# A change to a kernel

A Trainium2 kernel in raw Bass. Each change is traced through the code before it is run; then its result is given, and at the end why.

## The inputs

From the reference program:

~~~python
D_MODEL = 1024
BATCH = 1
SEQ = 512
DEPTH = 2
CHUNK = 64
N_MIXERS = 2
EPS = 1e-6
A_HEADS = 16
A_KV_HEADS = 4
A_GROUP = A_HEADS // A_KV_HEADS
A_HEAD_DIM = 64
A_WINDOW = 128
A_WIN_CHUNKS = A_WINDOW // CHUNK
A_BAND = A_WIN_CHUNKS * CHUNK
A_QKV_DIM = (A_HEADS + 2 * A_KV_HEADS) * A_HEAD_DIM
REL_BUCKETS = 32
REL_MAX_DIST = 128
B_HEADS = 4
B_KEY_DIM = D_MODEL // 2
B_VAL_DIM = D_MODEL
B_HK = B_KEY_DIM // B_HEADS
B_HV = B_VAL_DIM // B_HEADS
B_GATE_RANK = 16
B_GATE_NORM = 16.0
B_IN_DIM = 2 * B_KEY_DIM + 2 * B_VAL_DIM + B_GATE_RANK
D_FF = 2816
CONV_W = 3
N_A_LAYERS = (DEPTH + 1) // 2
N_B_LAYERS = DEPTH // 2
NEG = -1e30
kernel_name = "hybrid_swa_sink_gla_convffn"
_drawn_inputs = setup_inputs
def setup_inputs(seed: int = 0) -> dict:
    key = jax.random.key(seed)
    ks = jax.random.split(key, 20)
    f32 = jnp.float32
    nrm = lambda k, shape, scale: jax.random.normal(k, shape, f32) * scale
    return {
        "x": nrm(ks[0], (BATCH, SEQ, D_MODEL), 1.0),
        "mix_norm": 1.0 + nrm(ks[1], (DEPTH, D_MODEL), 0.05),
        "ffn_norm": 1.0 + nrm(ks[2], (DEPTH, D_MODEL), 0.05),
        "final_norm": 1.0 + nrm(ks[3], (D_MODEL,), 0.05),
        "rel_bias": nrm(ks[4], (REL_BUCKETS, A_HEADS), 0.5),
        "a_w_qkv": nrm(ks[5], (N_A_LAYERS, D_MODEL, A_QKV_DIM), D_MODEL ** -0.5),
        "a_sinks": nrm(ks[6], (N_A_LAYERS, A_HEADS), 0.5),
        "a_w_o": nrm(ks[7], (N_A_LAYERS, A_HEADS * A_HEAD_DIM, D_MODEL), (A_HEADS * A_HEAD_DIM) ** -0.5),
        "b_w_in": nrm(ks[8], (N_B_LAYERS, D_MODEL, B_IN_DIM), D_MODEL ** -0.5),
        "b_w_gate": nrm(ks[9], (N_B_LAYERS, B_GATE_RANK, B_KEY_DIM), B_GATE_RANK ** -0.5),
        "b_gate_bias": nrm(ks[10], (N_B_LAYERS, B_KEY_DIM), 0.1),
        "b_norm": 1.0 + nrm(ks[11], (N_B_LAYERS, B_HV), 0.05),
        "b_w_o": nrm(ks[12], (N_B_LAYERS, B_VAL_DIM, D_MODEL), B_VAL_DIM ** -0.5),
        "f_w_up": nrm(ks[13], (DEPTH, D_MODEL, 2 * D_FF), D_MODEL ** -0.5),
        "f_conv_w": nrm(ks[14], (DEPTH, CONV_W, D_FF), CONV_W ** -0.5),
        "f_conv_b": nrm(ks[15], (DEPTH, D_FF), 0.02),
        "f_w_down": nrm(ks[16], (DEPTH, D_FF, D_MODEL), D_FF ** -0.5),
    }
def setup_inputs(seed=0):
    import zlib
    import numpy as np
    out = dict(_drawn_inputs(seed))
    spreads = {}
    factors = {'a_sinks': 8.0, 'f_conv_b': 3.413}
    for name, (base, spread) in spreads.items():
        noise = np.random.default_rng([zlib.crc32(name.encode()), seed]).standard_normal(out[name].shape)
        drawn = base * np.exp(spread * noise) if base else spread * noise
        out[name] = __import__('jax').numpy.asarray(drawn.astype(out[name].dtype))
    for name, factor in factors.items():
        out[name] = (out[name] * factor).astype(out[name].dtype)
    return out
~~~

## The kernel

This version passes the check below. Parts that the changes do not touch are left out, as marked.

~~~python
from contextlib import ExitStack
import numpy as np
import concourse.bass as bass
from concourse import mybir
F32, F32R, U32 = mybir.dt.float32, mybir.dt.float32r, mybir.dt.uint32
ALU, ACT, AX = mybir.AluOpType, mybir.ActivationFunctionType, mybir.AxisListType
P = 128
T = 512
D = 1024
KT_D = D // P
FF = 2816
FT = FF // P
CHUNK = 64
# ... lines 14 to 16 left out
A_HEADS, KV, HD = 16, 4, 64
A_SCALE = HD ** -0.5
BH, HK, HV = 4, 128, 256
B_SCALE = HK ** -0.5
RANK = 16
LO = 32
GATE_NORM = 16.0
# ... lines 24 to 30 stand in the diff
B_V, B_Q, B_K, B_G, B_O = 64, 72, 76, 80, 88
UP1 = 96
UP = (UP0, UP1)
F0, PAIRS = (0, 12), (6, 5)
AL_COUNT = (0, 2 * PAIRS[0] + 1)
AL_LAYER = 2 * (PAIRS[0] + PAIRS[1]) + 2
PRODUCTS = ("Z1", "W11", "W12", "Z2", "Z4", "Z3", "W22")
ROUNDS = ((("Z1", 0), ("W11", 0), ("W12", 0), ("Z2", 0), ("Z4", 0), ("Z3", 0)),
          (("Z1", 1), ("W22", 0), ("W11", 1), ("W12", 1), ("Z2", 1), ("Z4", 1), ("Z3", 1)),
          (("Z1", 2), ("W22", 1), ("W11", 2), ("W12", 2), ("Z2", 2), ("Z4", 2), ("Z3", 2)),
          (("W11", 3), ("W22", 2), ("Z1", 3), ("Z2", 3), ("Z4", 3), ("Z3", 3), ("W12", 3), ("W22", 3)))
# ... lines 42 to 48 stand in the diff
def trunk(nc, xT, gains, w_qkv, sinks, rel_bias, w_o, w_bin, w_ga, w_gate, b_norm, w_bo, w_up, conv_w, conv_b,
          w_down0, w_down1, onehot, ident, causal, causal_pair, out, bias_rows):
    with ExitStack() as ctx:
        place_at = [-(-nc.sbuf_base // 64) * 64]
        def place(name, shape, dt=F32, at=None):
            size = 4 * int(np.prod(shape[1:]))
# ... lines 55 to 63 left out
        XH = place("XH", [P, KT_D, T], F32R)
        XL = place("XL", [P, KT_D, T], F32R)
# ... lines 66 to 68 left out
        for slot, at in enumerate((42, 50, 0, 8)):
            at = weights_at + at * KIB
            WH.append(place(f"WH{slot}", [P, D], F32R, at=at))
            WL.append(place(f"WL{slot}", [P, D], F32R, at=at + 4 * KIB))
            WRAW.append(place(f"WRAW{slot}", [P, D], at=at + 4 * KIB))
        DH, DL, DRAW = {}, {}, {}
        for slot, name in enumerate(("Z4", "Z3", "W22", "Z1", "W11", "Z2", "W12")):
# ... lines 76 to 81 left out
        GA = place("GA", [P, KT_D, P], F32R)
        ONESR = place("ONESR", [P, P], F32R)
        ONES = ONESR[:].bitcast(F32)
# ... lines 85 to 90 left out
        place_at[0] += -(-4 * (2 * PAIRS[0] * 7 * TH + 8 * TH + 2 * (T + 2)) // 64) * 64
        X = place("X", [P, KT_D, T])
        R = place("R", [P, T])
        STD = place("STD", [P, T])
        SS = place("SS", [P, T])
        Z3RAW = place("Z3RAW", [P, PAIRS[0] * P], at=place_at[0] - 8 * T)
        SQ = place("SQ", [P, 2, T])
        CV = place("CV", [P, 2, T], at=place_at[0] - 8 * T)
        CONSTS = 14
        IDENT = place("IDENT", [P, P])
        CAUSAL = place("CAUSAL", [P, P])
        CAUSAL2 = place("CAUSAL2", [P, P])
        GAIN = place("GAIN", [P, 5, KT_D])
        CONVW = place("CONVW", [P, 2, FT, 3])
# ... lines 105 to 107 left out
        EPSC = place("EPSC", [P, 1])
# ... lines 109 to 116 left out
        RMS = place("RMS", [P, 4])
# ... lines 118 to 123 left out
        half = 4 * PAIRS[0] * 7 * TH
        AH = place("AH", [P, PAIRS[0], 7, TH], F32R, at=region)
        AL = place("AL", [P, PAIRS[0], 7, TH], F32R, at=region + half)
        place_at[0] = region + 2 * half
        RW = place("RW", [P, 8, TH])
        sums_at = place_at[0] - 32 * TH
# ... lines 130 to 134 left out
        KT = place("KT", [P, KV, 2, T])
        VT = place("VT", [P, 2, T])
# ... lines 137 to 139 left out
        PB = place("PB", [P, 2, 4, P])
        PT = place("PT", [P, 2, 4, P])
        BIAS = place("BIAS", [P, KV, 4, P])
# ... lines 143 to 149 left out
        fifth_raw_a = place("FIFTH_RAW_A", [P, D], at=spare_at)
        fifth_lo_a = place("FIFTH_LO_A", [P, D], F32R, at=spare_at)
        fifth_hi_a = place("FIFTH_HI_A", [P, D], F32R, at=spare_at + 4 * D)
        place_at[0] = region
        EP = place("EP", [P, BH, T])
        EN = place("EN", [P, BH, T])
        EU = place("EU", [P, BH, T])
        VV = place("VV", [P, 4, BH * HV])
        S = place("S", [P, NCH // 2, HV])
# ... lines 159 to 163 left out
        GK = place("GK", [P, 4, T], at=y_at + 16 * T * 2)
# ... lines 165 to 169 left out
        AM = place("AM", [P, 2, 4, P])
# ... lines 171 to 173 left out
        fifth_raw_b = nc.alloc_sbuf_tensor_at("FIFTH_RAW_B", [P, D], F32, offset=vtt_at)
# ... lines 175 to 177 left out
        PS = ctx.enter_context(nc.psum_tensor("PS", [P, 8, T], F32))
# ... lines 179 to 188 left out
        sq_ready, ss_ready = sem("sq_ready"), sem("ss_ready")
        ssh_ready, ssl_ready, onesr_ready = sem("ssh_ready"), sem("ssl_ready"), sem("onesr_ready")
        gah_ready, wgr_ready = sem("gah_ready"), sem("wgr_ready")
        ms_done, std_ready, r_ready = sem("ms_done"), sem("std_ready"), sem("r_ready")
# ... lines 193 to 221 left out
        last_sq_ready = sem("last_sq_ready")
        diag_ready, r_spread = sem("diag_ready"), sem("r_spread")
        gained, pool_fin = sem("gained"), sem("pool_fin")
        fin_ready, out_written = sem("fin_ready"), sem("out_written")
# ... lines 226 to 240 left out
        def _(sp):
            def load(u, src):
                if u >= SLOTS:
                    sp.wait_ge(unit_done, u - SLOTS + 1)
                sp.dma_start(WRAW[u % SLOTS][:], src).then_inc(raw_landed[u % SLOTS], 16)
            def load_fifth(u, src):
                sp.wait_ge(hi_ready, u - SLOTS + 1)
                sp.dma_start(fifth[u][0][:], src).then_inc(raw_landed[0], 16)
            def load_all(u0, src, first, n):
                with sp.Fori(first, n - SLOTS + 1, SLOTS) as i:
                    for s in range(SLOTS):
                        sp.wait_ge(unit_done, i + (u0 + s - SLOTS + 1))
                        sp.dma_start(WRAW[s][:], src[bass.ds(i + s, 1)].rearrange("a p c -> p (a c)"))\
                          .then_inc(raw_landed[s], 16)
            def load_down(n, name):
                sp.dma_start(DRAW[name][:, 0:down_cols(n)], quarter(n, name)).then_inc(plain[name], 16)
            def load_21(n, name):
                sp.dma_start(with_sum(n, name)[:, 0:down_cols(n)], quarter(n, "W21"))\
                    .then_inc(first_half[name, n % 2], 16)
            def load_up(layer, chunk):
                u0, n = UP[layer], 4 * (2 * layer + chunk)
                first, last = 2 * F0[chunk], 2 * (F0[chunk] + 2 * PAIRS[chunk])
                load_all(u0, w_up[layer], first + (SLOTS if chunk else 0), last - SLOTS)
# ... lines 264 to 267 left out
                for j in range(last - SLOTS, last):
                    load(u0 + j, w_up[layer, j])
                sp.wait_ge(conv_ready, FT * layer + F0[chunk] + 2 * PAIRS[chunk])
                load_21(n + 1, "Z1")
                sp.wait_ge(unit_done, u0 + last)
                load_down(n, "W22")
            def load_round(n, src, next_unit):
                r = n % 4
                if r == 1:
                    sp.wait_ge(down_lo["Z1"], n + 1)
                    load_21(n + 2, "Z1")
                if r:
                    sp.wait_ge(down_done, COUNT[n - 1, "W22"])
                    load_down(n, "W22")
                if r < 3:
                    sp.wait_ge(down_done, COUNT[n, "W11"])
                    load_down(n + 1, "W11")
                    sp.wait_ge(down_done, COUNT[n, "W12"])
                    load_down(n + 1, "W12")
                if r == 0:
                    layer, chunk = n // 8, n // 4 % 2
                    sp.wait_ge(al_ready, AL_LAYER * layer + AL_COUNT[chunk] + 2 * PAIRS[chunk] + 1)
# ... lines 290 to 292 left out
                if r == 1:
                    sp.wait_ge(down_lo["Z3"], n + 1)
# ... lines 295 to 298 left out
            def load_chunk(n0, src=None, next_unit=0):
                for n in range(n0, n0 + 4):
                    load_round(n, src, next_unit)
                if src is not None:
                    sp.wait_ge(down_done, COUNT[n0 + 3, "Z3"])
                    load(next_unit + 2, src[2])
                    sp.wait_ge(down_done, COUNT[n0 + 3, "W22"])
                    load(next_unit + 3, src[3])
            sp.dma_start(WRAW[0][:, 0:D // 2], w_qkv[0, :, 0:D // 2]).then_inc(first_landed, 16)
            sp.dma_start(X[:, 0:2], xT[:, 0:2]).then_inc(x_landed[0], 16)
            sp.dma_start(WRAW[0][:, D // 2:D], w_qkv[0, :, D // 2:D]).then_inc(raw_landed[0], 16)
            sp.dma_start(X[:, 2:4], xT[:, 2:4]).then_inc(x_landed[1], 16)
            sp.dma_start(X[:, 4:6], xT[:, 4:6]).then_inc(x_landed[2], 16)
            sp.dma_start(X[:, 6:8], xT[:, 6:8]).then_inc(x_landed[3], 16)
# ... lines 313 to 326 left out
            sp.wait_ge(vtt_done, 8)
            sp.wait_ge(kd_ready, 4)
            sp.wait_ge(ku_ready, 4)
            load_fifth(B_O + 4, w_bo[4])
            for u in range(B_O + 5, UP1):
                load(u, w_bo[u - B_O])
            load_up(1, 0)
# ... lines 334 to 350 stand in the diff
            mm = nc.tensor.matmul
            def product(s, bank, hi, lo, kbs, wkb, start=True, stop=True, part_ready=None, wh=None, wl=None):
                wh, wl = wh or WH[s], wl or WL[s]
                last = None
                for n, kb in enumerate(kbs):
                    if part_ready is not None:
                        pe.wait_ge(part_ready[0], part_ready[1] + kb + 1)
                    c = (wkb + n) * P
                    for w, x in ((wh, hi), (wh, lo), (wl, hi)):
                        last = mm(PS[:, bank], w[:, c:c + P], x[:, kb],
                                  start=start and n == 0 and w is wh and x is hi,
                                  stop=stop and n == len(kbs) - 1 and w is wl)
                return last
            def unit(u, s, hi, lo, bank=None, banks=4, evacuated=None, **kw):
# ... lines 365 to 369 left out
                product(s, s if bank is None else bank, hi, lo, range(KT_D), 0, **kw).then_inc(unit_done, 1)
            def mean_square(st):
                if st == 0:
                    pe.wait_ge(ss_ready, KT_D)
                    mm(PS[:, B4], ONES, SS[:], start=True, stop=True).then_inc(ms_done, 1)
                    return
                pe.wait_ge(ssl_ready, st)
                mm(PS[:, B4], ONESR[:], SSH[:], start=True, stop=False)
                mm(PS[:, B4], ONESR[:], SSL[:], start=False, stop=True).then_inc(ms_done, 1)
# ... lines 379 to 401 left out
            def down_product(n, name, bank, start, ready=None):
                pe.wait_ge(down_lo[name], n + 1)
                x = BLOCK[name]
                for kb in range(PAIRS[n // 4 % 2]):
                    if ready is not None:
                        pe.wait_ge(al_ready, ready(kb))
                    c = slice(kb * P, (kb + 1) * P)
                    for w, act_part in ((DH[name], AH), (DH[name], AL), (DL[name], AH)):
                        last = mm(PS[:, bank, 0:TH], w[:, c], act_part[:, kb, x],
# ... lines 411 to 413 left out
                last.then_inc(down_done, 1)
# ... lines 415 to 471 left out
            mm(PS[0:A_HEADS, B5, 0:REL], RB[0:32, :], HOT[0:32, :], start=True, stop=True).then_inc(tb_done, 1)
# ... lines 473 to 483 left out
            pe.wait_ge(std_ready, 1)
            for bank, half, first in V_TILES:
                for f in range(2):
                    c = half * 2 * P + f * P
                    last = nc.tensor.transpose(PS[:, bank, c:c + P], VT[:, f, first:first + P], IDENT[:])
            last.then_inc(vt_done, 1)
            unit(5, 1, XH, XL)
            def scores(k):
# ... lines 492 to 500 left out
                for j in range(2):
                    for half in range(2):
# ... lines 503 to 505 left out
                        last = mm(PS[:, B4 + k % 2, c:c + P], q, keys[:, first:first + P], start=True, stop=True)
                last.then_inc(scores_done, 1)
            def turn_probs(k):
# ... lines 509 to 511 left out
                for i in range(4):
                    last = nc.tensor.transpose(PS[:, B6, i * P:(i + 1) * P], PB[:, k % 2, i], IDENT[:])
                last.then_inc(pt_done, 1)
            def values(k):
# ... lines 516 to 519 left out
                for j in range(2):
                    for half in range(2):
                        last = mm(PS[64 * half:64 * half + 64, B7, j * P:(j + 1) * P],
# ... lines 523 to 527 left out
            for k in range(16):
                g, p = divmod(k, 4)
                if g < 3:
# ... lines 531 to 534 left out
                    last = out_part(u, range(4 * (k % 2), 4 * (k % 2) + 4), XH, XL, k % 2 == 0, k % 2 == 1)
# ... lines 536 to 571 left out
            for kb in range(KT_D):
                pe.wait_ge(xl_ready, 2 * KT_D + kb + 1)
                for x in (XH, XL):
                    last = mm(PS[:, B5], GA[:, kb], x[:, kb], start=kb == 0 and x is XH,
                              stop=kb == KT_D - 1 and x is XL)
            last.then_inc(ga_done, 1)
            def gate_logits(t):
# ... lines 579 to 583 left out
                mm(PS[:, B6 + t % 2], GAT[:, t * P:(t + 1) * P], WGR[:], start=True, stop=True).then_inc(z_done, 1)
            def cumulate(h):
# ... lines 586 to 588 left out
                for t in range(4):
                    last = mm(PS[:, B6 + h % 2, t * P:(t + 1) * P], GK[:, t, h * HK:(h + 1) * HK], CAUSAL[:],
                              start=True, stop=True)
                last.then_inc(cum_done, 1)
            def turn_values(j):
                pe.wait_ge(unit_evac, B_V + j + 1)
                if j == 0:
                    pe.wait_ge(std_ready, 3)
# ... lines 597 to 600 left out
                for t in range(4):
                    last = nc.tensor.transpose(PS[:, B4 + j % 2, t * P:(t + 1) * P],
                                               VTT[:, j % 2, t * P:(t + 1) * P], IDENT[:])
                last.then_inc(vtt_done, 1)
# ... lines 605 to 617 left out
            def head_scores(h):
# ... lines 619 to 624 left out
                for p in range(4):
                    c = slice(p * P, (p + 1) * P)
                    mm(PS[:, B4, c], EN[:, h, c], EP[:, h, c], start=True, stop=True)
                    first, second = slice(p * P, p * P + CHUNK), slice(p * P + CHUNK, (p + 1) * P)
                    last = mm(PS[0:CHUNK, B4, second], EU[:, h, first], EP[:, h, second], start=True, stop=True)
                last.then_inc(a_done, 1)
            def head_keys(h):
                pe.wait_ge(carried, 2 * h + 1)
                for p in range(4):
                    c = slice(p * P, (p + 1) * P)
                    last = nc.tensor.transpose(PS[:, B5, c], EU[:, h, c], IDENT[:])
                last.then_inc(kut_done, 1)
            def state_updates(h):
# ... lines 638 to 640 left out
                for p in range(3):
                    mm(PS[:, B6 + p // 2, (p % 2) * HV:(p % 2 + 1) * HV], KUT[:, p],
                       VV[:, p, h * HV:(h + 1) * HV], start=True, stop=True).then_inc(u_done, 1)
            def outputs(h):
# ... lines 645 to 647 left out
                for vt in range(2):
# ... lines 649 to 651 left out
                    for p in range(4):
                        c = slice(p * P, (p + 1) * P)
                        last = mm(PS[:, 2 + vt, c], VV[:, p, v0:v0 + P], AM[:, h % 2, p], start=True, stop=p == 0)
                        if p:
                            last = mm(PS[:, 2 + vt, c], S[:, p, vt * P:(vt + 1) * P], EP[:, h, c],
                                      start=False, stop=True)
                    last.then_inc(o_done, 1)
            def head_square(h):
# ... lines 660 to 662 left out
                mm(PS[:, B4], ONES, SQ[:, 0], start=True, stop=True).then_inc(hms_done, 1)
            for h in range(BH):
# ... lines 665 to 668 left out
                unit(u, u % 4, XH, XL, bank=0, banks=2)
# ... lines 670 to 692 left out
                out_part(u, range(6, 8), YH, YL, False, True).then_inc(unit_done, 1)
            unit(B_O + 4, 0, YH, YL, wh=fifth[B_O + 4][1], wl=fifth[B_O + 4][2])
            for u in range(B_O + 5, B_O + 8):
                unit(u, u % 4, YH, YL)
            up_phase(1, 3, 0)
            down_phase(1, 0)
# ... lines 699 to 714 stand in the diff
                    pe.wait_ge(diag_ready, t + 1)
# ... lines 716 to 725 stand in the diff
            A = nc.scalar.activation
            def unit_hi(u, s, landed):
                act.wait_ge(raw_landed[s], landed)
                nc.scalar.copy(WH[s][:], WRAW[s][:]).then_inc(hi_ready, 1)
            def hi_unit(u):
                if u in fifth:
                    act.wait_ge(raw_landed[0], 16 * (u // 4) + 16)
                    nc.scalar.copy(fifth[u][1][:], fifth[u][0][:]).then_inc(hi_ready, 1)
                else:
                    unit_hi(u, u % 4, 16 * (u // 4) + 16)
            def after_wait(m):
                return slice(m, m + 1) if isinstance(m, int) else bass.ds(act.snap(m), 1)
            def x_hi(st, m):
                A(XH[:, m:m + 1, :], X[:, m:m + 1, :], ACT.Copy, scale=GAIN[:, st, m:m + 1]).then_inc(xh_ready, 1)
            def x_square(st, m):
                if KT_D * st + m >= 2:
                    act.wait_ge(ss_ready, m + (KT_D * st - 1))
                A(SQ[:, m % 2], X[:, m], ACT.Square).then_inc(sq_ready, 1)
            def x_tile(st, m, m_even=None):
                par = m % 2 if m_even is None else m_even
                if not isinstance(m, int) or KT_D * st + m >= 2:
                    act.wait_ge(ss_ready, m + (KT_D * st - 1))
                tile = after_wait(m)
                if st < 4:
                    A(XH[:, tile, :], X[:, tile, :], ACT.Copy, scale=GAIN[:, st, tile]).then_inc(xh_ready, 1)
                A(SQ[:, par:par + 1, :], X[:, tile, :], ACT.Square).then_inc(sq_ready, 1)
            def std(st):
                if st:
                    act.wait_ge(ss_ready, KT_D * (st + 1))
                    nc.scalar.copy(SSH[:], SS[:]).then_inc(ssh_ready, 1)
                act.wait_ge(ms_done, st + 1)
                A(STD[:], PS[:, B4], ACT.Sqrt, bias=EPSC[:], scale=1.0 / D).then_inc(std_ready, 1)
            def gate_conv(layer, m, par):
                act.wait_ge(unit_evac, 2 * m + (UP[layer] + 2))
                tile = after_wait(m)
                A(CV[:, par], GS[:, par, 2:T + 2], ACT.Identity, bias=CONVB[:, layer, tile],
                  scale=CONVW[:, layer, tile, 2]).then_inc(c0_ready, 1)
            def gate_silu(layer, m, par):
                act.wait_ge(conv_ready, FT * layer + m + 1)
                A(CV[:, par], CV[:, par], ACT.Silu).then_inc(silu_ready, 1)
            def even_hi(layer, m, kb):
                act.wait_ge(t_ready, FT * layer + m + 1)
                pair = after_wait(kb)
                nc.scalar.copy(AH[:, pair, 0:2].rearrange("p o b t -> p (o b) t"), RW[:, 1:3]).then_inc(ah_ready, 1)
            def odd_hi(layer, m, kb):
                act.wait_ge(t_ready, FT * layer + m + 1)
                pair = after_wait(kb)
                nc.scalar.copy(AH[:, pair, 2:7].rearrange("p o b t -> p (o b) t"), RW[:, 3:8]).then_inc(ah_ready, 1)
            def weight_hi(n, name):
# ... lines 775 to 784 left out
                c = slice(0, down_cols(n))
                raw = with_sum(n, name) if name in ("Z1", "Z3") else DRAW[name]
                nc.scalar.copy(DH[name][:, c], raw[:, c]).then_inc(down_hi[name], 1)
            def up_steps(layer, chunk):
# ... lines 789 to 821 left out
                nc.scalar.copy(AH[:, kb, 2:4], RW[:, 3:5]).then_inc(ah_ready, 1)
                act.wait_ge(t_ready, FT * layer + f + 2)
                nc.scalar.copy(AH[:, kb, 4:7], RW[:, 5:8]).then_inc(ah_ready, 1)
# ... lines 825 to 866 left out
            act.dma_start(GAIN[:], gains).then_inc(gain_landed, 16)
# ... lines 868 to 925 left out
            for bank, tiles in ((B5, V[:, 0, 0:2]), (B6, V[:, 0, 2:4]), (B7, V[:, 1, 1:3]), (B4, V[:, 1, 3:4])):
                n = 2 if bank != B4 else 1
                nc.scalar.copy(tiles, PS[:, bank, 0:2 * P * n].rearrange("p (t f) -> p t f", t=n)).then_inc(v_copied, 1)
            hi_unit(7)
            def softmax_exp(k):
# ... lines 931 to 933 left out
                for i in range(4):
                    A(PB[:, k % 2, i], SB[:, k % 2, i], ACT.Exp, bias=NM[:, k % 2, i:i + 1],
                      accum_out=SUM[:, k % 2, i:i + 1])
                A(ES[:, k % 2], SM[:, k % 2], ACT.Exp).then_inc(exp_done, 1)
            def probs_copy(k):
# ... lines 939 to 941 left out
                nc.scalar.copy(PT[:, k % 2], PS[:, B6].rearrange("p (i c) -> p i c", i=4)).then_inc(pt_ready, 1)
# ... lines 943 to 947 left out
            def o_hi(k):
                act.wait_ge(pv_done, k + 1)
                nc.scalar.copy(o_tiles(OH, k), o_view(k)).then_inc(oh_ready, 1)
# ... lines 951 to 974 left out
            def decays(h):
                act.wait_ge(cum_done, h + 1)
                nc.scalar.copy(EU[:, h], PS[:, B6 + h % 2]).then_inc(c_copied, 1)
                A(EP[:, h], PS[:, B6 + h % 2], ACT.Exp, scale=1.0 / GATE_NORM)
                A(EN[:, h], PS[:, B6 + h % 2], ACT.Exp, scale=-1.0 / GATE_NORM).then_inc(e_ready, 1)
                act.wait_ge(d_ready, h + 1)
                A(EU[:, h], EU[:, h], ACT.Exp, scale=1.0 / GATE_NORM)
                A(DEC[:, h], CL[:, h], ACT.Exp, scale=1.0 / GATE_NORM).then_inc(ln_ready, 1)
            def values_copy(j):
                act.wait_ge(vtt_done, j + 1)
                nc.scalar.copy(VV[:, :, j * P:(j + 1) * P], PS[:, B4 + j % 2].rearrange("p (t f) -> p t f", t=4))\
                   .then_inc(vv_ready, 1)
            def gates(t0):
                for t in (t0, t0 + 1):
                    act.wait_ge(z_done, t + 1)
                    A(GT[:, t, 0], PS[:, B6 + t % 2], ACT.Abs).then_inc(act_step, 1)
                for t in (t0, t0 + 1):
                    act.wait_ge(act_step, 3 * t0 + 2)
                    A(GT[:, t, 0], GT[:, t, 0], ACT.Exp, scale=-1.0).then_inc(act_step, 1)
                for t in (t0, t0 + 1):
                    act.wait_ge(act_step, 3 * t0 + 4)
                    A(GT[:, t, 1], GT[:, t, 0], ACT.Ln, bias=1.0).then_inc(act_step, 1)
# ... lines 997 to 1005 left out
            def head_keys(h):
                act.wait_ge(kut_done, h + 1)
                nc.scalar.copy(KUT[:], PS[:, B5].rearrange("p (i c) -> p i c", i=4)).then_inc(kut_ready, 1)
            def head_outputs(h):
                for vt, o in ((0, EN), (1, EU)):
                    act.wait_ge(o_done, 2 * h + vt + 1)
                    nc.scalar.copy(o[:, h], PS[:, 2 + vt]).then_inc(act_step, 1)
                    if h >= 1 and vt == 0:
                        act.wait_ge(hms_done, h)
                    A(SQ[:, vt], PS[:, 2 + vt], ACT.Square).then_inc(o_ready, 1)
            def head_std(h):
# ... lines 1017 to 1019 left out
                A(STD[:], PS[:, B4], ACT.Sqrt, bias=EPSC[:], scale=1.0 / HV).then_inc(hstd_ready, 1)
            def silu(j):
                act.wait_ge(unit_evac, B_G + j + 1)
                A(SG[:, j], SG[:, j], ACT.Silu).then_inc(sg_ready, 1)
            def head_hi(h):
                for vt in range(2):
                    act.wait_ge(y_ready, 2 * h + vt + 1)
                    nc.scalar.copy(YH[:, 2 * h + vt], (EN if vt == 0 else EU)[:, h]).then_inc(yh_ready, 1)
# ... lines 1028 to 1045 left out
                act.wait_ge(unit_evac, B_O + m + 1)
                x_tile(3, m)
                if m >= 1:
                    hi_unit(B_O + 4 + m)
            ffn(1, 3)
            A(WARM[:, 1:2], EPSC[:], ACT.Sqrt)
            for half in range(2):
# ... lines 1053 to 1066 stand in the diff
            steps = [0]
            def link(instruction):
                steps[0] += 1
                instruction.then_inc(dve_step, 1)
                dve.wait_ge(dve_step, steps[0])
            def lo(u, s):
# ... lines 1073 to 1081 left out
            def tile_of(m):
                return slice(m, m + 1) if isinstance(m, int) else bass.ds(m, 1)
            def x_lo(st, m):
                tile = tile_of(m)
                dve.wait_ge(xh_ready, m + (KT_D * st + 1))
                stt(XL[:, tile, :], X[:, tile, :], GAIN[:, st, tile], XH[:, tile, :].bitcast(F32),
                    ALU.mult, ALU.subtract).then_inc(xl_ready, 1)
            def x_add(u_last, m, bank, n=1):
                tile = tile_of(m)
                dve.wait_ge(unit_done, u_last + 1)
                tt(X[:, tile, :], PS[:, bank:bank + 1], X[:, tile, :], ALU.add).then_inc(unit_evac, n)
            def square_lo(st):
                dve.wait_ge(ssh_ready, st)
                tt(SSL[:], SS[:], SSH[:].bitcast(F32), ALU.subtract).then_inc(ssl_ready, 1)
            def inverse_rms(st):
                if st:
                    square_lo(st)
                dve.wait_ge(std_ready, st + 1)
                nc.vector.reciprocal(R[:], STD[:]).then_inc(r_ready, 1)
                dve.wait_ge(r_ready, st + 1)
            def evacuate_gate(layer, m, par):
                dve.wait_ge(unit_done, UP[layer] + 2 * m + 1)
                tt(GS[:, par, 2:T + 2], PS[:, 2 * par], R[:], ALU.mult).then_inc(unit_evac, 2)
            def convolve(layer, m, par):
# ... lines 1106 to 1108 left out
                stt(CV[:, par], GS[:, par, 1:T + 1], CONVW[:, layer, tile, 1], CV[:, par], ALU.mult, ALU.add)                    .then_inc(c1_ready, 1)
                dve.wait_ge(c1_ready, f + 1)
                stt(CV[:, par], GS[:, par, 0:T], CONVW[:, layer, tile, 0], CV[:, par], ALU.mult, ALU.add)                    .then_inc(conv_ready, 1)
            def halves(t):
                return t.rearrange("p (h t) -> p h t", h=2)
            def values(layer, m, par):
                dve.wait_ge(unit_done, UP[layer] + 2 * m + 2)
                tt(RW[:, 3 * par:3 * par + 2], halves(PS[:, 2 * par + 1]), halves(R[:]), ALU.mult)\
# ... lines 1117 to 1125 left out
            def even_sums(layer, m):
                gated(layer, m, 0)
                stt(RW[:, 2], RW[:, 1], -1.0, RW[:, 0], ALU.mult, ALU.subtract).then_inc(t_ready, 1)
            def odd_sums(layer, chunk, m, kb):
# ... lines 1130 to 1133 left out
                stt(RW[:, 7], RW[:, 5], -1.0, RW[:, 4], ALU.mult, ALU.subtract).then_inc(t_ready, 1)
# ... lines 1135 to 1144 left out
            def weight_lo(n, name):
                dve.wait_ge(down_hi[name], n + 1)
                c = slice(0, down_cols(n))
                raw = with_sum(n, name) if name in ("Z1", "Z3") else DRAW[name]
                tt(DL[name][:, c], raw[:, c], DH[name][:, c].bitcast(F32), ALU.subtract).then_inc(down_lo[name], 1)
            def sum_z2(n):
# ... lines 1151 to 1154 left out
                c = slice(0, down_cols(n))
                tt(DRAW["Z2"][:, c], with_sum(n, "Z1")[:, c], DRAW["W11"][:, c], ALU.add).then_inc(summed["Z2"], 1)
            def sum_z4(n):
# ... lines 1158 to 1163 left out
                c = slice(0, down_cols(n))
                tt(DRAW["Z4"][:, c], DRAW["Z2"][:, c], DRAW["W12"][:, c], ALU.add).then_inc(summed["Z4"], 1)
            def take(n, name, bank, m, tokens, op, behind=None):
# ... lines 1167 to 1169 left out
                x = X[:, 2 * (n % 4) + m, tokens]
                tt(x, x, PS[:, SETS[n % 2][bank], 0:TH], op).then_inc(x_taken, 1)
            t1, t2 = slice(TH, T), slice(0, TH)
# ... lines 1173 to 1337 left out
            for t in range(2):
                dve.wait_ge(unit_done, A_K + t + 1)
                for half in range(2):
                    rows = slice(64 * half, 64 * half + 64)
                    last = tt(KT[rows, 2 * t + half, half], PS[rows, t], R[rows], ALU.mult)
# ... lines 1343 to 1359 left out
            def softmax_max(k):
# ... lines 1361 to 1366 left out
                bias = BIAS[:, g].rearrange("p i c -> p (i c)")
                bias = items(bias) if p == 0 else bias[:, 2 * P:].unsqueeze(1).to_broadcast([P, 2, 2 * P])
# ... lines 1369 to 1416 left out
            link(tt(KS[:, 0], PS[:, B5], R[:], ALU.mult))
            for first in GA_ROWS:
                rows = slice(first, first + RANK)
                nc.vector.tensor_copy(GAT[rows, :], KS[rows, 0]).then_inc(gah_ready, 1)
            dve.wait_ge(gah_ready, 4)
            rows = slice(2 * LO, 2 * LO + RANK)
            tt(GAT[rows, :], KS[rows, 0], GAT[rows, :].bitcast(F32), ALU.subtract).then_inc(ga_ready, 1)
            def log_gates(t):
                dve.wait_ge(act_step, 3 * (t - t % 2) + t % 2 + 5)
                stt(GK[:, t], PS[:, B6 + t % 2], 0.0, GT[:, t, 1], ALU.min, ALU.subtract).then_inc(gk_ready, 1)
# ... lines 1427 to 1434 left out
            for j in range(16):
                u = B_V + j
                dve.wait_ge(unit_done, u + 1)
                if j < 8:
                    if j >= 2:
                        dve.wait_ge(vtt_done, j - 1)
                    tt(VTT[:, j % 2], PS[:, j % 4], R[:], ALU.mult).then_inc(unit_evac, 1)
                elif j < 12:
                    h = j - 8
                    dve.wait_ge(epr_ready, h + 1)
                    stt(EP[:, h], PS[:, j % 4], B_SCALE, EP[:, h], ALU.mult, ALU.mult).then_inc(unit_evac, 1)
                else:
# ... lines 1447 to 1449 left out
                    tt(KS[:, h % 2], PS[:, j % 4], R[:], ALU.mult).then_inc(unit_evac, 1)
# ... lines 1451 to 1467 left out
            def states(h):
                for p in range(3):
# ... lines 1470 to 1473 left out
                    else:
                        dve.wait_ge(st_ready, 3 * h + p)
                        stt(S[:, p + 1], S[:, p], DEC2[:, h, p:p + 1], u, ALU.mult, ALU.add).then_inc(st_ready, 1)
            def head_norm(h):
                dve.wait_ge(hstd_ready, h + 1)
                link(nc.vector.reciprocal(STD[:], STD[:]))
                for vt, o in ((0, EN), (1, EU)):
                    link(stt(o[:, h], o[:, h], BNORM[:, vt:vt + 1], STD[:], ALU.mult, ALU.mult))
# ... lines 1482 to 1487 left out
            for h in range(BH):
# ... lines 1489 to 1494 left out
                tt(SG[:, 2 * h], PS[:, 0], R[:], ALU.mult).then_inc(unit_evac, 1)
                states(h)
                dve.wait_ge(unit_done, u + 2)
                tt(SG[:, 2 * h + 1], PS[:, 1], R[:], ALU.mult).then_inc(unit_evac, 1)
# ... lines 1499 to 1512 left out
            def last_square(half, behind):
                tokens = (t2, t1)[half]
                dve.wait_ge(x_taken, COUNT[15, behind])
                last = X[:, KT_D - 1, tokens]
                tt(SQ[:, 1, tokens], last, last, ALU.mult).then_inc(last_sq_ready, 1)
            def last_inverse(half):
                dve.wait_ge(std_ready, 5 + half)
                inverse = RMS[:, 2 * half:2 * half + 2]
                link(nc.vector.reciprocal(inverse, inverse))
                for t in (2 * half, 2 * half + 1):
                    ts(STD[:, t * P:(t + 1) * P], IDENT[:], RMS[:, t:t + 1], None, ALU.mult).then_inc(diag_ready, 1)
            def last_scale(half, tiles):
                tokens = (t2, t1)[half]
# ... lines 1526 to 1535 stand in the diff
            take_w12(15)
            last_inverse(0)
            take_w22(15)
# ... lines 1539 to 1546 stand in the diff
            def link(instruction):
                steps[0] += 1
                instruction.then_inc(pool_step, 1)
                pool.wait_ge(pool_step, steps[0])
            def sum_square(st, m, par=None):
                par = m % 2 if par is None else par
                pool.wait_ge(sq_ready, m + (KT_D * st + 1))
                if isinstance(m, int) and m == 0:
                    if st:
                        pool.wait_ge(std_ready, st)
                    nc.gpsimd.tensor_copy(SS[:], SQ[:, 0]).then_inc(ss_ready, 1)
                    pool.wait_ge(ss_ready, KT_D * st + 1)
                else:
                    nc.gpsimd.tensor_tensor(SS[:], SS[:], SQ[:, par], ALU.add).then_inc(ss_ready, 1)
                    pool.wait_ge(ss_ready, m + (KT_D * st + 1))
            def ffn(layer, st):
                for j in range(2):
                    sum_square(st, 6 + j)
                pool.wait_ge(r_ready, st + 1)
# ... lines 1566 to 1587 left out
            nc.gpsimd.memset(STD[:, 0:P], 1.0).then_inc(ones_set, 1)
            pool.wait_ge(ones_set, 1)
            nc.gpsimd.memset(EPSC[:], EPS).then_inc(eps_set, 1)
# ... lines 1591 to 1597 left out
            pool.wait_ge(ss_ready, KT_D)
# ... lines 1599 to 1619 left out
            low = slice(3 * LO, 4 * LO)
            nc.gpsimd.tensor_tensor(WGR[low, :], WG[low, :], WGR[low, :].bitcast(F32), ALU.subtract).then_inc(wgr_ready, 1)
            pool.wait_ge(wgr_ready, 2)
            for h in range(BH):
                pool.wait_ge(e_ready, h + 1)
                if h == 0:
                    pool.wait_ge(r_ready, 3)
                nc.gpsimd.tensor_tensor(EP[:, h], EP[:, h], R[:], ALU.mult).then_inc(epr_ready, 1)
# ... lines 1628 to 1636 left out
            def head_sum(h):
                pool.wait_ge(o_ready, 2 * h + 2)
                nc.gpsimd.tensor_tensor(SQ[:, 0], SQ[:, 0], SQ[:, 1], ALU.add).then_inc(hsum_ready, 1)
                pool.wait_ge(hsum_ready, h + 1)
            for h in range(BH):
# ... lines 1642 to 1644 left out
                for n, (t, j) in enumerate(((EU, 0), (EP, 1))):
# ... lines 1646 to 1648 left out
                    pool.wait_ge(carried, 2 * h + n + 1)
                if h >= 1:
                    head_sum(h - 1)
            head_sum(3)
            for m in range(6):
                sum_square(3, m)
# ... lines 1655 to 1665 stand in the diff
    n = np.abs(rel)
    large = exact + (np.log(np.maximum(n, 1).astype(np.float32) / exact) / np.log(128 / exact)
                     * (half - exact)).astype(np.int32)
    bucket = np.where(rel > 0, half, 0) + np.where(n < exact, n, np.minimum(large, half - 1))
    return (bucket[None, :] == np.arange(32)[:, None]).astype(np.float32)
def _causal_pair():
# ... lines 1672 to 1681 left out
def kernel(x, mix_norm, ffn_norm, final_norm, rel_bias, a_w_qkv, a_sinks, a_w_o, b_w_in, b_w_gate, b_gate_bias,
# ... lines 1683 to 1699 left out
    w_up = np.stack([_units(f_w_up[n].reshape(D, 2, FT, P).transpose(0, 2, 1, 3).reshape(D, 2 * FF), KT_D)
# ... lines 1701 to 1721 left out
    return np.ascontiguousarray(np.asarray(got).transpose(2, 1, 0)).reshape(1, T, D)
~~~

## The check

Each version is built for the chip and then run in the instruction-level simulator with its race detector on. The run must end, and the outputs must be finite and agree with the reference within bounds. A version can fail by a data race, a semaphore race, a deadlock, NaN or inf, wrong values, a read of memory that it has not written, or a refusal by the build. The simulator fills memory that was never written with NaN and refuses most reads of bytes that still belong to an earlier tile.

## Change 1, to the kernel above

~~~diff
--- before.py
+++ after.py
@@ -24,7 +24,7 @@
 REL = 2 * P - 64
 SLOTS = 4
 TH = T // 2
-DVE_TILES = 6
+DVE_TILES = (5, 6)
 ROW, PHASE = 512, 128
 A_K, A_V, A_Q, A_O = 0, 2, 4, 12
 UP0 = 20
@@ -42,7 +42,7 @@
 COUNT = {(4 * chunk + n, name): 28 * chunk + i + 1
          for chunk in range(4) for i, (name, n) in enumerate(sum(ROUNDS, ()))}
 BLOCK = {"W11": 0, "Z1": 1, "Z4": 2, "W12": 3, "Z2": 4, "Z3": 5, "W22": 6}
-END_BANKS = ((4, 5), (6, 2))
+END_BANKS = (((4, 4), 5), ((2, 3), 6))
 V_TILES = ((5, 0, 0), (5, 1, 128), (6, 0, 256), (6, 1, 384), (7, 0, 64), (7, 1, 192), (4, 0, 320))
 B4, B5, B6, B7 = 4, 5, 6, 7
 SETS = ((4, 5, 6), (7, 0, 1))
@@ -334,17 +334,21 @@
             load_chunk(8, w_up[1, 2 * F0[1]:], UP1 + 2 * F0[1])
             load_up(1, 1)
             load_chunk(12)
-            stores = 0
+            stores, scaled, by_pool = 0, 0, 0
             for half, pieces in enumerate((((0, 3), (3, 5)), ((0, 1), (1, 3), (3, 5)))):
-                tokens = slice(half * TH, (half + 1) * TH)
+                tokens, tiles = slice(half * TH, (half + 1) * TH), DVE_TILES[half]
                 for m0, m1 in pieces:
-                    sp.wait_ge(fin_ready, DVE_TILES * half + m1)
+                    sp.wait_ge(fin_ready, scaled + m1)
                     sp.dma_start(out[:, m0:m1, tokens], X[:, m0:m1, tokens]).then_inc(out_written, 16)
-                sp.wait_ge(pool_fin, (KT_D - DVE_TILES) * (half + 1))
-                sp.dma_start(out[:, DVE_TILES:, tokens], X[:, DVE_TILES:, tokens]).then_inc(out_written, 16)
-                sp.wait_ge(fin_ready, DVE_TILES * (half + 1))
-                sp.dma_start(out[:, DVE_TILES - 1, tokens], X[:, DVE_TILES - 1, tokens]).then_inc(out_written, 16)
-                stores += len(pieces) + 2
+                by_pool += KT_D - tiles
+                sp.wait_ge(pool_fin, by_pool)
+                sp.dma_start(out[:, tiles:, tokens], X[:, tiles:, tokens]).then_inc(out_written, 16)
+                if pieces[-1][1] < tiles:
+                    sp.wait_ge(fin_ready, scaled + tiles)
+                    sp.dma_start(out[:, tiles - 1, tokens], X[:, tiles - 1, tokens]).then_inc(out_written, 16)
+                    stores += 1
+                scaled += tiles
+                stores += len(pieces) + 1
             sp.wait_ge(out_written, 16 * stores)
         @block.tensor
         def _(pe):
@@ -699,16 +703,15 @@
             w22(11)
             up_phase(1, 3, 1)
             down_phase(1, 1)
-            def sums(half):
-                pe.wait_ge(ss_ready, KT_D * 5 - 2)
-                pe.wait_ge(sq_ready, KT_D * 5 - 1 + half)
-                pe.wait_ge(last_sq_ready, half + 1)
+            def sums(half, squares, start, stop):
                 for j in range(2):
+                    bank = END_BANKS[half][0][j]
+                    column = j if half == 0 else 0
                     tokens = slice((2 * half + j) * P, (2 * half + j + 1) * P)
-                    for i, squares in enumerate((SS, SQ[:, 0], SQ[:, 1])):
-                        last = mm(PS[:, END_BANKS[half][0], j:j + 1], squares[:, tokens], ONES[:, 0:1],
-                                  start=i == 0, stop=i == 2)
-                last.then_inc(ms_done, 1)
+                    for i, square in enumerate(squares):
+                        last = mm(PS[:, bank, column:column + 1], square[:, tokens], ONES[:, 0:1],
+                                  start=start and i == 0, stop=stop and i == len(squares) - 1)
+                return last
             def spread(half):
                 for j in range(2):
                     t = 2 * half + j
@@ -716,10 +719,16 @@
                     last = mm(PS[:, END_BANKS[half][1], j * P:(j + 1) * P], ONES, STD[:, t * P:(t + 1) * P],
                               start=True, stop=True)
                 last.then_inc(r_spread, 1)
-            sums(0)
+            pe.wait_ge(ss_ready, KT_D * 5 - 2)
+            pe.wait_ge(sq_ready, KT_D * 5 - 1)
+            pe.wait_ge(last_sq_ready, 1)
+            sums(0, (SS, SQ[:, 0], SQ[:, 1]), True, True).then_inc(ms_done, 1)
             w22(15)
             spread(0)
-            sums(1)
+            pe.wait_ge(sq_ready, KT_D * 5)
+            sums(1, (SS, SQ[:, 0]), True, False)
+            pe.wait_ge(last_sq_ready, 2)
+            sums(1, (SQ[:, 1],), False, True).then_inc(ms_done, 1)
             spread(1)
         @block.scalar
         def _(act):
@@ -1053,14 +1062,18 @@
                 tokens = slice(half * TH, (half + 1) * TH)
                 if half == 0:
                     act.wait_ge(ss_ready, KT_D * 5 - 3)
+                    act.wait_ge(sq_ready, KT_D * 5 - 2)
+                    A(X[:, 5, tokens], X[:, 5, tokens], ACT.Copy, scale=GAIN[:, 4, 5:6]).then_inc(gained, 1)
                 act.wait_ge(x_taken, COUNT[15, ("Z4", "W12")[half]])
                 A(SQ[:, 0, tokens], X[:, 6, tokens], ACT.Square).then_inc(sq_ready, 1)
                 A(X[:, 6, tokens], X[:, 6, tokens], ACT.Copy, scale=GAIN[:, 4, 6:7]).then_inc(gained, 1)
                 act.wait_ge(last_sq_ready, half + 1)
                 A(X[:, 7, tokens], X[:, 7, tokens], ACT.Copy, scale=GAIN[:, 4, 7:8]).then_inc(gained, 1)
                 act.wait_ge(ms_done, 5 + half)
-                A(RMS[:, 2 * half:2 * half + 2], PS[:, END_BANKS[half][0], 0:2], ACT.Sqrt, bias=EPSC[:],
-                  scale=1.0 / D).then_inc(std_ready, 1)
+                mean = PS[:, 4, 0:2] if half == 0 else PS[:, 2:4, 0]
+                A(RMS[:, 2 * half:2 * half + 2], mean, ACT.Sqrt, bias=EPSC[:], scale=1.0 / D).then_inc(std_ready, 1)
+                act.wait_ge(r_spread, half + 1)
+                nc.scalar.copy(R[:, tokens], PS[:, END_BANKS[half][1], 0:TH]).then_inc(r_ready, 1)
         @block.vector
         def _(dve):
             tt, stt, ts = nc.vector.tensor_tensor, nc.vector.scalar_tensor_tensor, nc.vector.tensor_scalar
@@ -1526,10 +1539,7 @@
                 dve.wait_ge(r_spread, half + 1)
                 spread = PS[:, END_BANKS[half][1], 0:TH]
                 for m in tiles:
-                    if m == 1:
-                        nc.vector.tensor_copy(R[:, tokens], spread).then_inc(r_ready, 1)
-                        dve.wait_ge(r_ready, 5 + half)
-                    stt(X[:, m, tokens], X[:, m, tokens], GAIN[:, 4, m:m + 1], R[:, tokens] if m else spread,
+                    stt(X[:, m, tokens], X[:, m, tokens], GAIN[:, 4, m:m + 1], spread,
                         ALU.mult, ALU.mult).then_inc(fin_ready, 1)
             dve.wait_ge(ss_ready, KT_D * 5 - 2)
             last_square(0, "Z3")
@@ -1539,8 +1549,8 @@
             last_square(1, "W22")
             last_scale(0, range(0, 3))
             last_inverse(1)
-            last_scale(0, range(3, DVE_TILES))
-            last_scale(1, range(DVE_TILES))
+            last_scale(0, range(3, DVE_TILES[0]))
+            last_scale(1, range(DVE_TILES[1]))
         @block.gpsimd
         def _(pool):
             steps = [0]
@@ -1655,11 +1665,11 @@
             ffn(1, 3)
             for half in range(2):
                 tokens = slice(half * TH, (half + 1) * TH)
-                pool.wait_ge(gained, (KT_D - DVE_TILES) * (half + 1))
+                pool.wait_ge(gained, (3, 5)[half])
                 pool.wait_ge(r_ready, 5 + half)
-                for i, m in enumerate(range(DVE_TILES, KT_D)):
+                for m in range(DVE_TILES[half], KT_D):
                     nc.gpsimd.tensor_tensor(X[:, m, tokens], X[:, m, tokens], R[:, tokens], ALU.mult).then_inc(pool_fin, 1)
-                    pool.wait_ge(pool_fin, (KT_D - DVE_TILES) * half + i + 1)
+                    pool.wait_ge(pool_fin, 3 * half + m - DVE_TILES[half] + 1)
 def _one_hot():
     rel = np.arange(REL) - 127
     half, exact = 16, 8
~~~

### Trace

1. Hunks in order.
 - `DVE_TILES = (5, 6)`: per-half split of final scaling between Vector and Pool.
 - `END_BANKS`: half 0 sums in bank 4, spread in bank 5. Half 1 sums in banks 2 and 3, spread in bank 6.
 - SP: new counts on `fin_ready`, `pool_fin`, `out_written`.
 - PE: `sums` takes a list of squares. Half 1 is split around `last_sq_ready`.
 - ACT: scales tile 5 of half 0, reads `mean` through a new AP, and copies the spread bank into `R`, incrementing `r_ready`.
 - DVE: the copy into `R` is removed and all tiles read `spread`. The loop ranges change.
 - Pool: waits `gained` at 3 and 5, with new `pool_fin` counts.

2. SP counts.
 - Half 0: `fin_ready` waits 3 and 5 with `scaled` 0. `by_pool` = 3. The store covers tiles 5 to 7. `5 < 5` is false, so there is no extra store. This gives 3 stores and `scaled` = 5.
 - Half 1: waits 6, 8, 10. `by_pool` = 5. The store covers tiles 6 and 7. `5 < 6` is true, so it waits for 11 and stores tile 5. This gives 5 stores.
 - The total is 8, and the final wait is 128. DVE increments `fin_ready` 3+2+6 = 11 times and Pool increments `pool_fin` 3+2 = 5 times. All eight tiles of both halves are stored once.

3. Pool. Half 0 has m = 5, 6, 7 with waits 1, 2, 3. Half 1 has m = 6, 7 with waits 3+6-6+1 = 4, then 5. `gained` receives tiles 5, 6, 7 in half 0 and 6, 7 in half 1, so 3 and 5 are exact.

4. Is tile 5 scaled before its square has been read from it? `act.wait_ge(sq_ready, KT_D * 5 - 2)` is 38, that is 32+6: squares of tiles 0 to 5 in the fifth norm are complete. Only tokens 0:256 are gained. In half 1, DVE applies gain to tile 5 itself with `GAIN[:, 4, m:m + 1]`. In half 0, DVE stops at tile 4. No tile gets its gain twice or misses it.

5. PE sums. Half 0 uses bank 4, columns 0 and 1, with each column's three matmuls consecutive, so the second column's start harms nothing open. Half 1 leaves groups open across a wait: j=0 is bank 2 column 0, j=1 is bank 3 column 0. The Trainium skill's PSUM page says a first matmul clears has_written bits over its whole bank. Two open groups that both start in one bank and quadrant would break, but here each has its own bank. The later `sums(1, (SQ[:, 1],), False, True)` adds to set bits. The squares read match: `sq_ready` 40 covers SQ[:, 0] and `last_sq_ready` 2 covers SQ[:, 1]. `ss_ready` 38 was already waited for.

6. Who last used banks 2, 3 and 6? `SETS` uses 4, 5, 6 for round 14 and 7, 0, 1 for round 15. Banks 2 and 3 served the up phase, whose DVE results feed the down phase. Spread into bank 6 waits `diag_ready` 3, produced after `take_w22(15)` on DVE, so round 14's takes precede it. The body of `take_w22` is left out, but its place in the printed DVE order suffices.

7. `mean`: `PS[:, 4, 0:2]` is [128, 2]. `PS[:, 2:4, 0]` is [128, 2] with a 512-element step within the partition. The output is RMS columns 0:2 or 2:4. fp32 PSUM reads are legal for ACT. The single `ms_done` increment sits on the bank 3 matmul, and matmuls complete in program order, so bank 2 is finished too.

8. Is there a cycle? ACT half 0 waits `r_spread` 1, which needs PE `w22(15)`, then `spread(0)` on `diag_ready`. DVE `last_inverse(0)` needs `std_ready` 5, issued by ACT before that wait. PE then waits `sq_ready` 40, which ACT gives after its R copy and the W12 take, already passed on DVE. DVE `last_square(1)` feeds `last_sq_ready` 2, then `last_scale(0, range(0, 3))` waits the satisfied `r_spread` 1. `last_inverse(1)` waits `std_ready` 6, which ACT reaches. No cycle among the printed lines.

9. `r_ready`: four DVE increments, then ACT's fifth and sixth. ACT's copy follows PE's spread, which follows DVE's diagonal, long after the fourth increment. Old readers of `R` precede DVE's diagonal too. Pool reads R after 5 or 6, and DVE no longer reads it. The semaphore and the SBUF copy are ordered.

10. Who reads the spread bank? After `r_spread` reaches 1, ACT runs `nc.scalar.copy(R[:, tokens], PS[:, END_BANKS[half][1], 0:TH])` on bank 5, all 128 partitions. DVE, released by the same `dve.wait_ge(r_spread, half + 1)`, runs `stt(... spread ...)` on bank 5 for tiles 0, 1, 2. Does anything order these? DVE does not wait `r_ready` any more, and ACT does not wait `fin_ready`. The removed block performed the R copy on DVE itself, which kept one engine on the bank. DVE has only `take_w22(15)` and `last_square(1)` to finish first, and those can end near PE's spread, since `spread(0)` directly follows `w22(15)`.

11. Does read against read matter? The Trainium skill's PSUM page states that two engines on the same bank and quadrant at once raise a collision, ScalarE read with VectorE read included, with wrong data for the readers. Bank 6 in half 1 repeats the pattern: ACT copies it after `r_spread` 2 and DVE scales six tiles from it after the same value. By contrast, the printed `log_gates` reads bank B6 on DVE only after ACT's later `act_step`.

12. Weighing. Counts, coverage, accumulation groups and progress all close. The remaining fault is the unordered pair of bank 5 reads by ACT and DVE, met first in half 0, then bank 6. Both accesses only read, so a detector concerned only with writes would let it through and values would agree. Under the chip's bank rule it is a PSUM bank conflict. The forecast is a data race of that kind, with real doubt about whether read-read pairs are reported.

Verdict before the run: it fails with a data race (chance of passing: 45 in 100).

### Result

The version failed with a data race.

~~~text
PsumBankConflict: PSUM bank conflict (core 0): DVE READ(PS) and the earlier Activation READ(PS) both use PSUM bank 5, partitions 0-31, and nothing orders them: the earlier instruction is Activation instruction #698 and engine DVE is only synchronized with Activation instructions through #697.
Prior Instruction I-7205 : ACT TensorCopy wait:S[r_spread]>=1 out=[dt.float32@R_90_set:[[512, 128], [1, 256]]] in=[dt.float32@PS_set+2560:[[4096, 128], [1, 256]]]  update:S[r_ready]++1
Current Instruction I-9434 : DVE TensorScalarPtr wait:S[r_spread]>=1 out=[dt.float32@X_89_set:[[4096, 128], [1, 256]]] in=[dt.float32@X_89_set:[[4096, 128], [1, 256]], dt.float32@GAIN_99_set+32:[[40, 128], [1, 1]], dt.float32@PS_set+2560:[[4096, 128], [1, 256]]] op0=AluOpType.mult reverse0=False op1=AluOpType.mult reverse1=False apply_transpose=False is_tensor_scalar_addr=False is_scalar_tensor_tensor=True is_tensor_tensor_scan=False negate_second_output=False  update:S[fin_ready]++1
~~~

## Trying a fix

Step 10 found this: Activation #698 is the copy into `R`, the DVE instruction the first `stt` on `spread`, both reading bank 5. Bank 6 repeats it. DVE needs ACT's completion, so `last_scale` must wait on `r_ready`, covering both halves; the new shared read stays.

~~~diff
--- before.py
+++ after.py
@@ -1538,4 +1538,5 @@
                 tokens = (t2, t1)[half]
                 dve.wait_ge(r_spread, half + 1)
+                dve.wait_ge(r_ready, 5 + half)
                 spread = PS[:, END_BANKS[half][1], 0:TH]
                 for m in tiles:
~~~

Counts 5 and 6 of `r_ready` come from ACT's two copies, so bank 5 and then bank 6 have one reader at a time. No cycle appears: each copy needs only diagonals and squares that DVE issues before the wait. Count 6 may arrive during a wait for 5, but ACT's order puts it after the counted one. A later fault in half 1, hidden by the early stop, is the remaining risk. Chance of passing: 88 in 100.

The patched version passed the check.

The run confirms that with `dve.wait_ge(r_ready, 5 + half)` nothing is reported on bank 5 or bank 6, though the patched version was not run on a chip. The wait cures the fault by putting ACT's copy before DVE's reads of the bank. The try's "must wait on `r_ready`" is too strict, since the other order also serves: ACT could instead wait on `fin_ready` before copying, for 3 in half 0 and for 11 in half 1. A wait for 5 in half 0 would deadlock, because DVE's tiles 3 and 4 follow `last_inverse(1)`, which waits for the `std_ready` that ACT gives only after that copy. That order was not run. The forecast's "needs only diagonals and squares that DVE issues" is false: the copy into `R` also needs PE's `w22(15)` and Pool's `ss_ready`.

## Why change 1 failed

The deciding rule is on the Trainium skill's PSUM page: two engines may not use one bank and quadrant at once, reads against reads included. A shared wait on PE's `spread` orders each reader after the write and neither reader against the other. Before the change DVE did all these reads itself, in order. The page measured a hardware error and mostly wrong data for colliding readers, so on a chip the outputs could be wrong whenever the two reads overlap; that is not run here.

The trace in hindsight. The forecast before the first run was right. Step 10 decided it, and step 11 supplied the read-against-read rule. Step 6 rests partly on the left-out body of `take_w22` and on unseen takes, and step 8 was limited to printed lines. The result settles step 12's doubt: the checker reports an unordered read-read pair. Step 11's second pair, bank 6 in half 1, was never reported by itself, since the check stopped at bank 5; the patched version orders both pairs with one line.

To carry over. When a change moves one of several accesses to a PSUM bank and quadrant to another engine, check that something orders the two engines' accesses; a shared wait on the producer orders neither against the other, and reads alone can collide.
